# A change to a kernel

A Trainium2 kernel in raw Bass. Each change is traced through the code before it is run; then its result is given, and at the end why.

## The inputs

From the reference program:

~~~python
D_MODEL = 2048
BATCH = 1
SEQ = 256
DEPTH = 1
CHUNK = 64
Q_BLOCK = 128
HEAD_DIM = 128
N_HEADS = 4
BRANCH_W = N_HEADS * HEAD_DIM
N_BRANCH = 3
LEFT_CHUNKS = 8
BAND = (LEFT_CHUNKS + 1) * CHUNK
MAX_REL = 128
N_REL = 2 * MAX_REL + 1
QKVG_COLS = N_BRANCH * 4 * BRANCH_W
IN_COLS = QKVG_COLS + N_HEADS + N_BRANCH * D_MODEL
EPS = 1e-6
NEG = -1e30
CTX_LEN = 256
GRID_W = 64
N_DIR = 2
MIX_WIDTH = D_MODEL
GLA_HEADS = 4
GLA_WIDTH = MIX_WIDTH // 2
GLA_DV = GLA_WIDTH // GLA_HEADS
GLA_DK = GLA_DV // 2
GLA_LR = 16
GLA_NORMALIZER = 16.0
MLSTM_HEADS = 4
MLSTM_WIDTH = MIX_WIDTH - GLA_WIDTH
MLSTM_DV = MLSTM_WIDTH // MLSTM_HEADS
MLSTM_DK = MLSTM_DV // 2
D_FF = 128 * ((8 * D_MODEL // 3 + 127) // 128)
CONV_K = 3
PROJ_SIZES = (GLA_HEADS * GLA_DK, GLA_HEADS * GLA_DK, GLA_WIDTH, GLA_WIDTH, GLA_LR,
              MLSTM_HEADS * MLSTM_DK, MLSTM_HEADS * MLSTM_DK, MLSTM_WIDTH, MLSTM_WIDTH,
              N_DIR * 2 * MLSTM_HEADS)
PROJ_WIDTH = sum(PROJ_SIZES)
def setup_inputs(seed=0):
    out = dict(first_inputs(seed))
    for name, value in second_inputs(seed + 1).items():
        if name != "x":
            out[name + "_2"] = value
    return out
def setup_inputs(seed=0):
    import zlib
    import numpy as np
    out = dict(_drawn_inputs(seed))
    spreads = {}
    factors = {'norm_g': 5.242,
     'b_f': 51.096,
     'b_gate': 8.0,
     'qk_norm_g': 8.0,
     'b_mod_2': 18.256,
     'gla_g_norm_2': 26.152,
     'mlstm_g_norm_2': 200.0,
     'conv_b_2': 64.0,
     'ctx_2': 4.028,
     'c_ctx_2': 3.323,
     'g_norm1_2': 6.475,
     'g_norm2_2': 8.0,
     'gla_w_lr_2': 3.074,
     'gla_b_lr_2': 8.0}
    for name, (base, spread) in spreads.items():
        noise = np.random.default_rng([zlib.crc32(name.encode()), seed]).standard_normal(out[name].shape)
        drawn = base * np.exp(spread * noise) if base else spread * noise
        out[name] = __import__('jax').numpy.asarray(drawn.astype(out[name].dtype))
    for name, factor in factors.items():
        out[name] = (out[name] * factor).astype(out[name].dtype)
    return out
~~~

## The kernel

This version passes the check below. Parts that the changes do not touch are left out, as marked.

~~~python
import concourse.bass as bass
from concourse import mybir
import numpy as np
F32 = mybir.dt.float32
F32R = mybir.dt.float32r
I32 = mybir.dt.int32
ROOT_BITS = 0x5F3759DF
ALU = mybir.AluOpType
ACT = mybir.ActivationFunctionType
AX_X = mybir.AxisListType.X
P = 128
T = 256
RT = T // P
D = 2048
KC = D // P
NBLK = 512
UK = 2
SLOTS = 4
BU = KC // UK
HD = 128
HEADS = 4
BW = HEADS * HD
# ... lines 23 to 29 left out
FCH = FF // P
GDV = 256
NORMALIZER = 16.0
DC = D // NBLK
# ... lines 34 to 43 left out
U_FFN = U_OUT2 + DC * BU
FB = 22
U_DOWN = U_FFN + FB * BU
DU = (FCH + 1) // UK
# ... lines 48 to 110 left out
PE_MODS = 8
SUMS = 8
SUM_W = 2 * NBLK
PAIR_SUMS = (2, 3)
def mod_places():
    after, loads, copies = {}, {}, {}
# ... lines 117 to 154 left out
def build(nc, a):
# ... lines 156 to 164 left out
    cs = at("cs", [P, KC, 32], F32, 93.5)
    mrow = at("mrow", [P, NBLK], F32, 95.5)
    mraw = at("mraw", [P, SLOTS, UK, NBLK], F32, 97.5)
    x_sb = at("x_sb", [P, RT, D], F32, 113.5)
# ... lines 169 to 179 left out
    sg = at("sg", [P, RT, NBLK], F32, 193.5)
# ... lines 181 to 190 left out
    gbias = at("gbias", [P, 1], F32, 206.5)
    stat = at("stat", [P, 64], F32, 206.625)
# ... lines 193 to 202 left out
    xres = at("xres", [P, RT, D], F32, 161.5)
# ... lines 204 to 233 left out
    gtb = at("gtb", [P, D], F32, 129.5)
    gtr = at("gtr", [2, D], F32, 137.5)
    tmp_dn = at("tmp_dn", [P, RT, NBLK], F32, 191.5)
# ... lines 237 to 245 left out
    x2_sb = at("x2_sb", [P, RT, D], F32, 48)
    squares = at("squares", [P, RT, NBLK], F32, 195.5)
    gt2b = at("gt2b", [P, D], F32, 64)
    gfin = at("gfin", [P, D], F32, 72)
# ... lines 250 to 253 left out
    gemm_ps = nc.alloc_psum_tensor("gemm_ps", [P, 2, RT, NBLK], F32)
    ps = nc.alloc_psum_tensor("ps", [P, 4, NBLK], F32)
    pA, pB, pC, pD = (ps[:, i] for i in range(4))
# ... lines 257 to 263 left out
    def S(name):
        if name not in sems:
            sems[name] = nc.alloc_semaphore(name)
        return sems[name]
# ... lines 268 to 275 left out
    evac_act, evac_dve = S("evac_act"), S("evac_dve")
# ... lines 277 to 284 left out
    xv = a["x"].rearrange("o (r p) d -> p (o r) d", p=P)
    QKVG_COLS = NBR * 4 * BW
    GATE0 = QKVG_COLS + HEADS
    with nc.Block() as block:
        @block.sync
        def _(sp):
            def unit(q, slot, src):
                if not (isinstance(q, int) and q == 0):
                    sp.wait_ge(lo_done, 4 * q + slot + 1 - SLOTS)
                sp.dma_start(raw[:, slot, 0:src.shape[1], 0:src.shape[2]], src).then_inc(raw_in[slot], 16)
            def mod_unit(m, i):
                if not (isinstance(m, int) and 2 * m + i // SLOTS == 0):
                    sp.wait_ge(mod_used, BU * m + i + 1 - SLOTS)
                sp.dma_start(mraw[:, i % SLOTS], w_mod[:, UK * i:UK * i + UK, bass.ds(m * NBLK, NBLK)]).then_inc(mod_in[i % SLOTS], 16)
            def sum_unit(n, j):
                if isinstance(n, int) and 16 * n + j < SLOTS:
                    sp.wait_ge(mod_used, BU * (PE_MODS - 1) + 4 + j + 1)
                else:
                    sp.wait_ge(sum_used, 16 * n + j + 1 - SLOTS)
                src = w_mod[:, j, bass.ds(PE_MODS * NBLK + n * SUM_W, SUM_W)]
                sp.dma_start(mraw[:, j % SLOTS].rearrange("p k c -> p (k c)"), src).then_inc(mod_in[j % SLOTS], 16)
# ... lines 306 to 311 left out
            def fetches(block):
                def of(i):
                    for unit_of in MOD_LOADS.get((block, i), ()):
                        mod_unit(unit_of // BU, unit_of % BU)
# ... lines 316 to 321 stand in the diff
            sp.dma_start(vrows[48:52, :], a["qk_norm_g"].rearrange("o g p -> (o g) p")).then_inc(S("vec_in"), 16)
            sp.dma_start(vrows[52:54, :], a["gla_g_norm_2"].rearrange("o (j p) -> (o j) p", p=P)).then_inc(S("vec_in"), 16)
            sp.dma_start(vrows[54:56, :], a["mlstm_g_norm_2"].rearrange("o (j p) -> (o j) p", p=P)).then_inc(S("vec_in"), 16)
# ... lines 325 to 332 stand in the diff
                unit(i // SLOTS, i % SLOTS, w_in[:, UK * i:UK * i + UK, 0:NBLK])
            sp.dma_start(fl[:, 0, 0:HEADS], a["b_f"][0].partition_broadcast(P)).then_inc(S("wf_in"), 16)
            sp.wait_ge(S("wf_zero"), 1)
            sp.dma_start(wf[:, :, 0:HEADS], w_in[:, :, QKVG_COLS:GATE0]).then_inc(S("wf_in"), 16)
            sp.wait_ge(S("rel_ext"), 1)
            sp.dma_start(ext_d, rel_ext).then_inc(S("rel_out"), 16)
# ... lines 339 to 341 left out
            sp.wait_ge(S("rel_out"), 16)
            diagonals = bass.AP(tensor=ext_d.tensor, offset=1, ap=[[1, P], [384, HEADS], [1, T]])
            sp.dma_start(relb[:], diagonals).then_inc(S("rel_in"), 16)
# ... lines 345 to 347 left out
            for g in range(DC):
                if g:
                    sp.wait_ge(brow_set, g)
                sp.dma_start(bsrc[:, :], bg[0, g * NBLK:(g + 1) * NBLK].partition_broadcast(2)).then_inc(brow_in, 16)
# ... lines 352 to 356 left out
            with sp.Fori(0, DC // 2) as n:
                for c2 in range(2):
                    c = 2 * n + c2
                    for j in range(2):
                        sp.wait_ge(brow_set, DC + 2 * c + j)
                        sp.dma_start(bsrc[:, :], bg[0, bass.ds((j + 1) * D + c * NBLK, NBLK)].partition_broadcast(2)).then_inc(brow_in, 16)
# ... lines 363 to 381 left out
            def ffn_units(q, f, n):
                for i in range(BU):
                    slot = i % SLOTS
                    sp.wait_ge(lo_done, 4 * q + i + 1 - SLOTS)
                    dst = raw[:, slot, :, 0:2 * n].rearrange("p k (s c) -> p k s c", s=2)
                    for s in range(2):
                        sp.dma_start(dst[:, :, s], w_up2[:, UK * i:UK * i + UK, s, bass.ds(f, n)]).then_inc(raw_in[slot], 16)
            with sp.Fori(0, FB - 1) as i:
                ffn_units(U_FFN // SLOTS + 2 * i, T * i, T)
            ffn_units(U_FFN // SLOTS + 2 * (FB - 1), T * (FB - 1), P)
            with sp.Fori(0, DC // 2) as i:
                for k in range(2):
                    for u in range(DU):
                        s = DU * k + u
                        q = U_DOWN // SLOTS + 2 * DU // SLOTS * i + s // SLOTS
# ... lines 397 to 404 stand in the diff
        def _(pool):
            with pool.Fori(0, PE_MODS) as m:
                pool.wait_ge(mod_evac, m + 1)
                for g in range(4):
                    pool.dma_start(mod_d[g, :, bass.ds(m * NBLK, NBLK)], mrow[32 * g:32 * g + 2, :]).then_inc(mod_out, 16)
                pool.wait_ge(mod_out, 64 * (m + 1))
            def sum_store(lo, hi):
                for n in range(lo, hi):
                    pool.wait_ge(mod_evac, PE_MODS + n + 1)
                    for half in range(2):
                        col = PE_MODS * NBLK + n * SUM_W + half * NBLK
                        pool.dma_start(mod_d[0, 0:1, col:col + NBLK], mrow[32 * half:32 * half + 1, :]).then_inc(mod_out, 16)
                    pool.wait_ge(mod_out, 64 * PE_MODS + 32 * (n + 1))
            sum_store(0, 4)
            pool.wait_ge(evac_dve, 12)
            pool.dma_start(xres[:], xv).then_inc(S("xres_in"), 16)
            for r in range(2):
                for v in range(2):
                    for g in range(4):
                        at_row = 64 * v + 16 * g
                        pool.dma_start(mvr[at_row:at_row + 16, r], mod_d[g, r, v * D:(v + 1) * D].rearrange("(j p) -> j p", p=P)).then_inc(S("mvr_in"), 16)
            pool.dma_start(mvb[:, :], a["b_mod_2"][0, 0:2 * D].rearrange("(j p) -> j p", p=P)).then_inc(S("mvr_in"), 16)
# ... lines 427 to 434 left out
            pool.wait_ge(evac_dve, 16)
            pool.dma_start(x1_d, xres[:]).then_inc(S("x1_out"), 16)
# ... lines 437 to 442 left out
            pool.dma_start(gtr[0:1], mod_d[0, 0:1, 2 * D:3 * D]).then_inc(S("gtr_in"), 16)
            pool.dma_start(gtr[1:2], a["b_mod_2"][:, 2 * D:3 * D]).then_inc(S("gtr_in"), 16)
            pool.dma_start(xres[:], x1_d).then_inc(S("xres_in2"), 16)
            pool.dma_start(mvr[0:32, 0], mod_d[0, 0, 3 * D:5 * D].rearrange("(j p) -> j p", p=P)).then_inc(S("mvr_in2"), 16)
            pool.dma_start(mvb[:, :], a["b_mod_2"][0, 3 * D:5 * D].rearrange("(j p) -> j p", p=P)).then_inc(S("mvr_in2"), 16)
# ... lines 448 to 453 left out
            pool.wait_ge(evac_dve, 20)
            pool.dma_start(x2_d, xres[:]).then_inc(S("x2_out"), 16)
            pool.wait_ge(S("x2_out"), 16)
            pool.wait_ge(used, U_DOWN)
            pool.dma_start(x2_sb[:], x2_d).then_inc(S("x2_in"), 16)
            pool.dma_start(gfin[:], a["g_final_2"].partition_broadcast(P)).then_inc(S("x2_in"), 16)
            pool.wait_ge(S("f_fv"), FB)
            pool.dma_start(gtr2[0:1], mod_d[0, 0:1, 5 * D:6 * D]).then_inc(S("gtr2_in"), 16)
            pool.dma_start(gtr2[1:2], a["b_mod_2"][:, 5 * D:6 * D]).then_inc(S("gtr2_in"), 16)
        @block.scalar
        def _(act):
# ... lines 465 to 469 left out
            def split(q, slot, ffn=False):
# ... lines 471 to 473 left out
                act.activation(w_hi[:, slot], raw[:, slot], ACT.Copy).then_inc(hi_done, 1)
            def splits(q, lo, hi, ffn=False):
                for i in range(lo, hi):
                    split(q + i // SLOTS, i % SLOTS, ffn)
            def turned(use, g):
                G = BU * tr_use[use] + g
                act.wait_ge(S("tr_val"), G + 1)
                act.activation(a_hi[:, UK * g:UK * g + UK], tmpT[:, g % 2], ACT.Copy).then_inc(S("tr_hi"), 1)
            def head(r, h, i):
                hh = HEADS * r + h
                src = br[r % 2]
                if i == (5 if hh == 0 else 4):
# ... lines 486 to 489 left out
                    act.activation(qkgT[:, 1], pA[:, T:2 * T], ACT.Copy if r == 2 else ACT.Identity,
                                   scale=ks).then_inc(S("h_qkT"), 1)
                if i == (6 if r < 2 else 5):
                    if r < 2:
                        act.wait_ge(S("h_mx"), 4 * r + h + 1)
                        for rt in range(RT):
                            n = P * (rt + 1)
                            ins = act.activation(probs[:, rt, 0:n], pC[:, rt * T:rt * T + n], ACT.Exp,
                                                 bias=stat[:, 16 + rt:17 + rt], accum_out=stat[:, 20 + rt:21 + rt])
                        ins.then_inc(S("h_exp"), 1)
                    else:
                        act.wait_ge(S("h_L"), hh + 1)
                        me(act.activation(zwork[:, 0], pC[:, 0:3 * P], ACT.Abs))
                        me(act.activation(zwork[:, 0], zwork[:, 0], ACT.Exp, scale=-1.0))
                        act.activation(zwork[:, 0], zwork[:, 0], ACT.Ln, bias=1.0).then_inc(S("h_sp"), 1)
                if i == 8 and r == 2:
                    act.wait_ge(S("h_R"), h + 1)
                    act.activation(probsT[:, :], pC[:, 0:3 * P], ACT.Exp).then_inc(S("h_PTs"), 1)
                if i == 9:
# ... lines 509 to 523 stand in the diff
                    me(act.activation(fl[:, 3:5, 0:HEADS], fl[:, 1:3, 0:HEADS], ACT.Abs))
                    me(act.activation(fl[:, 3:5, 0:HEADS], fl[:, 3:5, 0:HEADS], ACT.Exp, scale=-1.0))
                    act.activation(fl[:, 3:5, 0:HEADS], fl[:, 3:5, 0:HEADS], ACT.Ln, bias=1.0).then_inc(S("f_sp"), 1)
            def bias_row(n, row_used):
# ... lines 528 to 530 left out
                act.activation(brow[0:2, :], bsrc[:, :], ACT.Identity, scale=stat[0:2, 46:47]).then_inc(brow_hi, 1)
            for seg in range(4):
                for b in range(4):
                    B = 4 * seg + b
                    if seg == 3:
                        bias_row(b, U_GATE0 + BU * (b - 1) + 6)
                    for i in range(2, 10):
# ... lines 538 to 543 stand in the diff
                            forget_gates(B, i)
                    act.wait_ge(used, BU * (B + 1))
                    if seg < 3:
                        act.activation(br[seg % 2][:, :, b * BW:(b + 1) * BW], gemm_ps[:, B % 2],
                                       ACT.Silu if b == 3 else ACT.Copy).then_inc(evac_act, 1)
                    else:
                        act.activation(xn[:, :, b * NBLK:(b + 1) * NBLK], gemm_ps[:, B % 2],
                                       ACT.Sigmoid).then_inc(evac_act, 1)
            splits(U_UP0 // SLOTS, 2, UPU * DC + 2)
            with act.Fori(0, DC) as c:
                q = U_PAIRS // SLOTS + 2 * PAIR // SLOTS * c
                for j in range(2):
                    bias_row(DC + 2 * c + j, U_PAIRS + 2 * PAIR * c + (6 if j else 6 - PAIR))
                    splits(q, PAIR * j + 2, PAIR * j + BU + 2)
                    act.wait_ge(used, U_PAIRS + 2 * PAIR * c + PAIR * j + BU)
                    act.wait_ge(evac_dve, DC + 2 * c + j)
                    act.activation(sg[:], gemm_ps[:, 0], ACT.Sigmoid).then_inc(evac_act, 1)
                    splits(q, PAIR * j + BU + 2, PAIR * j + PAIR + 2)
            def sums(src, rt):
# ... lines 563 to 578 stand in the diff
                return act.activation(out, out, ACT.Ln, bias=1.0)
            for c in range(DC):
                for i in range(2, 10):
                    if c == 0:
                        turned("merged", i - 2)
                    splits(U_OUT // SLOTS + 2 * c, i, i + 1)
                    if c == 1 and i in (4, 7):
                        if i == 4:
                            act.wait_ge(S("ctx_in"), 16)
                            act.wait_ge(evac_dve, 12)
# ... lines 589 to 591 left out
            for cb in range(6):
                for i in range(2, 10):
                    splits(U_CTX // SLOTS + 2 * cb, i, i + 1)
                    if cb == 5:
                        turned("x1", i - 2)
                    if cb == 1 and i in (3, 6):
                        act.wait_ge(evac_dve, 16)
                        sums(xres, (i - 3) // 3)
                act.wait_ge(used, U_CTX + BU * (cb + 1))
                dst = cm if cb < 3 else cg
                act.activation(dst[:, :, cb % 3 * NBLK:(cb % 3 + 1) * NBLK], gemm_ps[:, (B_CTX + cb) % 2], ACT.Copy).then_inc(evac_act, 1)
            pre = sx[:, 0:2].rearrange("p a b -> p (a b)").rearrange("p (t d g h) -> p t d g h", t=4, d=2, g=2)
            sp8 = sx[:, 2].rearrange("p (t d h) -> p t d h", t=4, d=2)
            def step(s):
# ... lines 606 to 612 left out
                if s == 20:
                    act.wait_ge(S("m_FM"), 1)
                    act.activation(sx[:, 6, 0:16], sx[:, 5, 0:16], ACT.Exp, scale=-1.0).then_inc(S("m_em"), 1)
# ... lines 616 to 627 left out
                if 34 <= s < 62:
                    h, i = (s - 34) // 7, (s - 34) % 7 + 2
                    if i == 2:
                        act.wait_ge(S("m_T"), h + 1)
                        act.activation(mkT[:, :], pA, ACT.Copy, scale=SCALE).then_inc(S("m_kT"), 1)
                    if i in (5, 7):
                        act.wait_ge(S("m_arg"), 2 * h + (i == 7) + 1)
                        act.activation(mpT[:, :], mpT[:, :], ACT.Exp, scale=-1.0).then_inc(S("m_exp"), 1)
# ... lines 636 to 638 left out
                if s == 62:
                    act.wait_ge(S("g_S"), 1)
                    act.activation(state[:, 0].rearrange("p h v -> p (h v)"), ps[:, 0:2].rearrange("p a b -> p (a b)"),
                                   ACT.Copy).then_inc(S("g_state"), 1)
# ... lines 643 to 651 left out
                if s in (73, 81, 89, 98):
                    h = (73, 81, 89, 98).index(s)
                    act.wait_ge(S("g_o"), 4 * h + 4)
                    act.activation(y[:, :, h * GDV:(h + 1) * GDV], pD.rearrange("p (r v) -> p r v", r=RT),
                                   ACT.Copy).then_inc(S("g_y"), 1)
            def head_squares(g, summed):
                for rt in range(RT):
                    me(act.activation(hsq[:, rt], y[:, rt, g * GDV:(g + 1) * GDV], ACT.Square,
                                      accum_out=sx[:, 8, 8 * rt + g:8 * rt + g + 1]))
                act.activation(stat[:, 40:41], gbias[:, 0:1], ACT.Copy).then_inc(summed, 1)
# ... lines 662 to 666 left out
            def gla_consume(k):
                gc, j = k // 2, k % 2
                h, c = gc // 4, gc % 4
                if j == 0 and gc and c % 2 == 0:
                    act.activation(sc[:, 2], take()[:, 0:P], ACT.Copy).then_inc(S("g_free"), 1)
                if k == 32:
                    return
                if j == 0 and c == 0:
                    bank = take()
# ... lines 676 to 678 left out
                    act.activation(gqT[:, 1], bank[:, T:2 * T], ACT.Copy).then_inc(S("g_free"), 1)
                if j == 0:
                    bank = take()
# ... lines 682 to 684 left out
                    act.activation(fq[:, gc % 2], bank[:, P:2 * P], ACT.Exp).then_inc(S("g_free"), 1)
                bank = take()
                if k >= 2:
                    act.wait_ge(S("g_sc"), k - 1)
                act.activation(ek[:, k % 2].rearrange("p l t -> p (l t)"), bank, ACT.Exp).then_inc(S("g_free"), 1)
            for xb in range(12):
# ... lines 691 to 694 left out
                at_col = ((xb + 2) % 4 if xb >= 8 else xb % 4) * NBLK
                dst = (xm, xg, gates)[xb // 4][:, :, at_col:at_col + NBLK]
                if xb == 0:
                    act.wait_ge(S("x1_out"), 16)
                act.activation(dst, gemm_ps[:, (B_X + xb) % 2],
                               ACT.Copy if xb < 8 else ACT.Sigmoid if xb < 10 else ACT.Silu).then_inc(evac_act, 1)
            for c in range(DC):
                for i in range(2, 10):
                    if c == 0:
                        turned("y", i - 2)
                    splits(U_OUT2 // SLOTS + 2 * c, i, i + 1)
                    if c == 0:
                        step(96 + i)
                    if c and i == 5:
                        act.wait_ge(evac_dve, 16 + c)
                        squares_of(c - 1, xres, lambda rt: y[:, rt, (c - 1) * NBLK:c * NBLK])
                    n = 8 * c + i - 8
# ... lines 712 to 720 stand in the diff
                    act.activation(sil[:, 0:finish], acc[:, 0:finish], ACT.Silu).then_inc(S("f_sil"), 1)
                if i == 5 and finish:
                    act.wait_ge(S("f_fv"), b - 1)
                    act.activation(ft_hi[:, bass.ds((b - 2) * 2, finish)], fv[:, 0:finish], ACT.Copy).then_inc(S("f_hi"), 1)
                if i == 6 and start:
                    act.wait_ge(S("f_T"), b)
                    src = pA[:, 0:start * T].rearrange("p (f y x) -> p f y x", f=start, y=4)
                    for f in range(start):
                        ins = act.activation(gp[:, f, 1:5, 1:65], src[:, f], ACT.Copy)
                    me(ins)
                    for f in range(start):
                        fc = (b - 1) * 2 + f
                        ins = act.activation(acc[:, f].rearrange("p (y x) -> p y x", y=4), gp[:, f, 0:4, 0:64], ACT.Identity,
                                             scale=cw[:, bass.ds(fc, 1)], bias=cw[:, bass.ds(9 * FCH + fc, 1)])
                    ins.then_inc(S("f_tap0"), 1)
            def ffn_block(b, par, start=2, finish=2):
# ... lines 737 to 744 left out
                act.activation(ub[:, par], gemm_ps[:, par], ACT.Copy).then_inc(evac_act, 1)
# ... lines 746 to 756 left out
            for i in range(2, 10):
                splits(U_DOWN // SLOTS, i, i + 1)
                ffn_hook(22, i, 0, 1, 2)
            for i in range(2, 10):
                splits(U_DOWN // SLOTS + 2, i, i + 1)
                ffn_hook(23, i, 1, 0, 1)
            splits(U_DOWN // SLOTS, 18, DU + 2)
            act.wait_ge(S("gt_ps"), DC + 1)
            act.activation(gt2b[:, :], ps[:].rearrange("p a b -> p (a b)"), ACT.Copy, scale=-1.0).then_inc(S("gt_in"), 1)
            splits(U_DOWN // SLOTS, DU + 2, DU + 4)
            for c in range(DC):
                if 0 < c < DC - 1:
# ... lines 769 to 777 stand in the diff
            def split(q, slot):
                dve.wait_ge(hi_done, 4 * q + slot + 1)
                dve.tensor_tensor(w_lo[:, slot], raw[:, slot], w_hi[:, slot].bitcast(F32), ALU.subtract).then_inc(lo_done, 1)
            def splits(q, lo, hi):
                for i in range(lo, hi):
                    split(q + i // SLOTS, i % SLOTS)
            def inverse_root(ss, r, mean_of, t, u):
                me(dve.tensor_scalar(t, ss, 1.0 / mean_of, EPS, ALU.mult, ALU.add))
                me(dve.tensor_scalar(r.bitcast(I32), t.bitcast(I32), 1, None, ALU.logical_shift_right))
                me(dve.tensor_scalar(r.bitcast(I32), r.bitcast(I32), -1.0, float(ROOT_BITS), ALU.mult, ALU.add))
                me(dve.tensor_scalar(t, t, -0.5, None, ALU.mult))
                for _ in range(3):
                    me(dve.tensor_tensor(u, r, r, ALU.mult))
                    me(dve.tensor_tensor(u, u, t, ALU.mult))
                    me(dve.scalar_tensor_tensor(out=r, in0=u, scalar=1.5, in1=r, op0=ALU.add, op1=ALU.mult))
            def turned(use, g, scale=None, bias=None):
# ... lines 794 to 797 left out
                bank = ps[:, g % 2]
                if scale is None:
                    dve.tensor_copy(tmpT[:, g % 2].rearrange("p a b -> p (a b)"), bank).then_inc(S("tr_val"), 1)
                else:
                    for k in range(UK):
                        kc = UK * g + k
                        b = bias[:, kc:kc + 1] if bias is not None else None
                        ins = dve.tensor_scalar(tmpT[:, g % 2, k], bank[:, k * T:(k + 1) * T], scale[:, kc:kc + 1], b,
                                                ALU.mult, ALU.add if bias is not None else ALU.bypass)
                    ins.then_inc(S("tr_val"), 1)
            def turned_rest(use, g):
# ... lines 809 to 814 stand in the diff
                    ins = dve.tensor_scalar(diag[:, rt], ident, stat[:, 34 + rt:35 + rt], None, ALU.mult)
                ins.then_inc(S("diag_set"), 1)
            def q_and_k(hh):
                h = hh % HEADS
                return br[hh // HEADS % 2][:, :, 0:2 * BW].rearrange("p r (t c) -> p r t c", t=2)[:, :, :, h * HD:(h + 1) * HD]
            def normed(n):
                inverse_root(stat[:, 0:4], stat[:, 4:8], HD, stat[:, 8:12], stat[:, 12:16])
                for rt in range(RT):
                    for t in range(2):
                        c = 2 * rt + t
                        ins = dve.tensor_scalar(qkn[:, rt, t], q_and_k(n)[:, rt, t], stat[:, 4 + c:5 + c], None, ALU.mult)
                ins.then_inc(S("h_pre"), 1)
            def head(r, h, i):
# ... lines 828 to 844 left out
                if i == 6 and r < 2:
                    dve.wait_ge(S("h_L"), hh + 1)
                    if r < 2:
# ... lines 848 to 850 left out
                        dve.tensor_scalar(stat[:, 16:18], stat[:, 18:20], -1.0, None, ALU.mult).then_inc(S("h_mx"), 1)
                if i == (7 if r < 2 else 6):
# ... lines 853 to 859 left out
                    else:
# ... lines 861 to 863 left out
                        dve.tensor_tensor(zwork[:, 1], zwork[:, 1], C("strict"), ALU.mult).then_inc(S("h_p"), 1)
# ... lines 865 to 867 left out
                if i == 9:
# ... lines 869 to 871 left out
                    dve.tensor_tensor(yT[:, :], pB[:, 0:T], qkgT[:, 2], ALU.mult).then_inc(S("h_y"), 1)
# ... lines 873 to 945 left out
            for seg in range(4):
                for b in range(4):
                    B = 4 * seg + b
# ... lines 949 to 960 left out
            for c in range(DC):
                splits(U_UP0 // SLOTS, UPU * c + 2, UPU * c + 4)
                dve.wait_ge(used, U_UP0 + UPU * (c + 1))
                cols = slice(c * NBLK, (c + 1) * NBLK)
# ... lines 965 to 997 left out
            def modulation_vectors():
# ... lines 999 to 1001 left out
                for j in range(2):
                    for kc in range(4):
                        at_col = 8 * (1 - j) + 2 * kc
# ... lines 1005 to 1053 left out
            def step(s):
# ... lines 1055 to 1094 left out
                if 23 <= s < 31:
# ... lines 1096 to 1098 left out
                    dst = y[:, t, 2 * BW + d * BW:2 * BW + (d + 1) * BW] if t < 2 else la[:, t - 2, d]
# ... lines 1100 to 1106 left out
                if 34 <= s < 62:
# ... lines 1108 to 1122 left out
                    if i in (5, 7):
# ... lines 1124 to 1126 left out
                        for n, (t, lo, hi) in enumerate(tiles[d]):
                            at0 = 2 * P * n
                            dst = mpT[:, at0:at0 + hi - lo]
# ... lines 1130 to 1132 left out
                        for q in (a0, a1):
                            dst = mpT[:, q * P:(q + 1) * P]
                            ins = dve.tensor_tensor(dst, dst, C("le" if d else "ge"), ALU.mult)
                        ins.then_inc(S("m_s"), 1)
                    if i == 8:
# ... lines 1138 to 1144 left out
                        for d in range(2):
                            for rt in range(RT):
                                dst = y[:, rt, D // 2 + h * GDV:D // 2 + (h + 1) * GDV]
                                src = (pD, pA)[d][:, rt * GDV:(rt + 1) * GDV]
# ... lines 1149 to 1179 left out
            def gated(g):
                cols = slice(g * GDV, (g + 1) * GDV)
# ... lines 1182 to 1186 left out
            def gla_mult(k):
# ... lines 1188 to 1192 left out
                if j == 0:
                    dve.wait_ge(S("g_free"), base_turn + 1)
                    dve.tensor_tensor(cr[:, rt], cr[:, rt], q if d != rt else kk, ALU.mult)
                    dve.tensor_tensor(fq[:, gc % 2], fq[:, gc % 2], q, ALU.mult).then_inc(S("g_f"), 1)
# ... lines 1197 to 1200 left out
                dve.tensor_tensor(ek[:, k % 2], ek[:, k % 2], bc(q, 4), ALU.mult).then_inc(S("g_mult"), 1)
            def gla_mask(k):
# ... lines 1203 to 1209 left out
                dve.tensor_tensor(masked[:], pC.rearrange("p (l t) -> p l t", l=4), lpair[:, d, 4 * j:4 * j + 4],
                                  ALU.mult).then_inc(S("g_masked"), 1)
# ... lines 1212 to 1219 left out
            for xb in range(12):
                for i in range(2, 10):
                    splits(U_X // SLOTS + 2 * xb, i, i + 1)
                    modulation(B_X + xb, i)
                    step(8 * xb + i)
            for c in range(DC):
                for i in range(2, 10):
# ... lines 1227 to 1229 left out
                    splits(U_OUT2 // SLOTS + 2 * c, i, i + 1)
                    if c == 0:
                        step(96 + i)
                    if c == 1 and i == 7:
                        dve.wait_ge(S("mv_ps"), 2)
                        mod_vectors(pC[:, 0:32], 124, vec[:, 32:48], pC[:, P:P + 32], parts=1)
                        dve.engine_nop().then_inc(S("mv_done"), 1)
                dve.wait_ge(S("gt_in"), c + 1)
# ... lines 1238 to 1243 stand in the diff
                me(ins)
# ... lines 1245 to 1251 stand in the diff
                    dve.wait_ge(S("f_sil"), b - 1)
                    dve.tensor_tensor(fv[:, 0:finish], sil[:, 0:finish], pB[:, 0:finish * T].rearrange("p (f t) -> p f t", f=finish),
                                      ALU.mult).then_inc(S("f_fv"), 1)
                if i == 6 and finish:
# ... lines 1256 to 1292 left out
            for i in range(2, 10):
                splits(U_DOWN // SLOTS, i, i + 1)
                ffn_hook(22, i, 0, 1, 2)
            for i in range(2, 10):
# ... lines 1297 to 1319 stand in the diff
                        halfway=None, turning=None, turned=None,
                        turning_next=None):
                if turning:
                    turned = turning[0]
# ... lines 1324 to 1354 left out
            def mod_group(m, half):
                if half == 0 and not (isinstance(m, int) and m == 0):
                    pe.wait_ge(mod_evac, m)
                for slot in range(SLOTS):
                    pe.wait_ge(mod_in[slot], 16 * (2 * m + half + 1))
# ... lines 1360 to 1410 left out
            def head(r, h, u):
                hh = HEADS * r + h
                src = br[r % 2]
# ... lines 1414 to 1469 left out
                if u == 6:
                    pe.wait_ge(S("h_PTs"), hh + 1)
                    pe.wait_ge(S("h_gT"), hh + 1)
                    v = src[:, :, 2 * BW + h * HD:2 * BW + (h + 1) * HD]
                    pe.matmul(pB[:, 0:T], v[:, 0], probsT[:, 0:T], start=True, stop=False)
                    pe.matmul(pB[:, P:T], v[:, 1], probsT[:, T:3 * P], start=False, stop=True).then_inc(S("h_O"), 1)
# ... lines 1476 to 1481 stand in the diff
                if (B, u) == (2, 1):
                    pe.wait_ge(S("f_copied"), 1)
                    stacked(fparts).then_inc(S("f_ps"), 1)
                if (B, u) == (3, 1):
                    pe.wait_ge(S("f_log"), 1)
                    lf = [fl[:, 5 + rt, 0:HEADS] for rt in range(RT)]
                    crow = pC[0:HEADS, 0:T]
                    pe.matmul(crow[:, 0:P], lf[0], C("neg_pre_in"), start=True, stop=True)
                    pe.matmul(crow[:, P:T], lf[0], C("neg_all"), start=True, stop=False)
                    pe.matmul(crow[:, P:T], lf[1], C("neg_pre_in"), start=False, stop=True).then_inc(S("f_c"), 1)
# ... lines 1492 to 1498 stand in the diff
                    B = 4 * seg + b
                    if B >= 2:
                        pe.wait_ge(evac_act, B - 1)
                    def after(u):
                        if seg:
                            head(seg - 1, b, u)
                        else:
                            forget_gates(B, u)
                        if seg == 3 and u == 4:
                            add_row(b, B % 2)
                        modulation(B, u)
                    product(BU * B, 0, B % 2, a_hi, a_lo, BU, after=after,
                            turning=("x", x_sb, True, 0) if B == 0 else None)
            pe.wait_ge(S("h_ylo"), NBR * HEADS)
            for c in range(DC):
                B = B_UP0 + c
                if c < 2:
                    pe.wait_ge(evac_act, B - 1)
                else:
                    pe.wait_ge(evac_dve, c - 1)
                product(U_UP0 + UPU * c, UPU * c, B % 2, ys_hi, ys_lo, UPU)
            pe.wait_ge(evac_dve, DC)
            with pe.Fori(0, DC // 2) as n:
                for c2 in range(2):
                    c = 2 * n + c2
                    for j in range(2):
# ... lines 1525 to 1532 left out
                        pe.wait_ge(evac_dve, DC + 2 * c + j)
                        product(u0 + BU, PAIR * j + BU, 1, ys_hi, ys_lo, UPU, chunk0=4 * (j + 1))
            pe.wait_ge(evac_dve, 12)
            for c in range(DC):
                pe.wait_ge(evac_dve, 12 + c - 1 if c else 12)
# ... lines 1538 to 1557 left out
            for cb in range(6):
                if cb < 2:
                    pe.wait_ge(evac_dve, 15 + cb)
# ... lines 1561 to 1574 left out
            def step(s):
# ... lines 1576 to 1614 left out
                if 28 <= s < 32:
# ... lines 1616 to 1620 left out
                    bank = (pC, pA)[m % 2]
# ... lines 1622 to 1691 left out
            def gla_fill(k):
# ... lines 1693 to 1701 left out
                if j == 0 and c == 0:
# ... lines 1703 to 1705 left out
                    bank = give()
# ... lines 1707 to 1711 left out
                if j == 0:
                    bank = give()
# ... lines 1714 to 1721 left out
                bank = give()
# ... lines 1723 to 1856 left out
~~~

## The check

Each version is built for the chip and then run in the instruction-level simulator with its race detector on. The run must end, and the outputs must be finite and agree with the reference within bounds. A version can fail by a data race, a semaphore race, a deadlock, NaN or inf, wrong values, a read of memory that it has not written, or a refusal by the build. The simulator fills memory that was never written with NaN and refuses most reads of bytes that still belong to an earlier tile.

## Change 1, to the kernel above

~~~diff
--- before.py
+++ after.py
@@ -316,6 +316,8 @@
                     for row in SUM_LOADS.get((block, i), ()):
                         sum_unit(row // 16, row % 16)
                 return of
+            for rt in range(RT):
+                sp.dma_start(x_sb[:, rt], xv[:, rt]).then_inc(S(f"x_in{rt}"), 16)
             sp.dma_start(cst[:, 0:P], a["const"][:, 0:P]).then_inc(S("ident_in"), 16)
             for i, name in enumerate(("norm_g", "g_norm1_2", "g_norm2_2")):
                 sp.dma_start(vrows[16 * i:16 * i + 16, :], a[name].rearrange("o (j p) -> (o j) p", p=P)).then_inc(S("vec_in"), 16)
@@ -325,8 +327,6 @@
             sp.dma_start(vrows[56:72, :], a["c_2"].rearrange("o (j p) -> (o j) p", p=P)).then_inc(S("vec_in"), 16)
             sp.dma_start(vrows[72:88, :], a["c_ctx_2"].rearrange("(j p) -> j p", p=P)).then_inc(S("vec_in"), 16)
             sp.dma_start(rrows[0:HEADS, 0:2 * MAX_REL + 1], a["rel_bias"].rearrange("o h m -> (o h) m")).then_inc(S("vec_in"), 16)
-            for rt in range(RT):
-                sp.dma_start(x_sb[:, rt], xv[:, rt]).then_inc(S(f"x_in{rt}"), 16)
             units(w_in, 0, 0, count=SLOTS)
             sp.dma_start(cst[:, P:], a["const"][:, P:]).then_inc(S("const_in"), 16)
             for i in range(SLOTS, BU):
@@ -397,8 +397,11 @@
                         rows = w_dn[:, UK * u:min(UK * u + UK, FCH), bass.ds((2 * i + k) * NBLK, NBLK)]
                         unit(q, s % SLOTS, rows)
             for n in range(4):
-                sp.wait_ge(S("out_done"), n + 1)
                 rt, cols = n // 2, slice(n % 2 * D // 2, (n % 2 + 1) * D // 2)
+                if n % 2 == 0:
+                    sp.wait_ge(S("out_left"), rt + 1)
+                else:
+                    sp.wait_ge(S("out_right"), 2 * (rt + 1))
                 sp.dma_start(out_v[:, rt, cols], x2_sb[:, rt, cols]).then_inc(S("out_in"), 16)
             sp.wait_ge(S("out_in"), 64)
         @block.gpsimd
@@ -509,15 +512,17 @@
                     act.wait_ge(S("h_y"), hh + 1)
                     act.activation(ys_hi[:, hh], yT[:, :], ACT.Copy).then_inc(S("h_yhi"), 1)
             act.wait_ge(S("eps_set"), 1)
+            me(act.activation(stat[:, 41:42], gbias[:, 0:1], ACT.Square))
             for rt in range(RT):
                 act.wait_ge(S(f"x_in{rt}"), 16)
                 act.activation(br[0][:, rt], x_sb[:, rt], ACT.Square, accum_out=stat[:, 32 + rt:33 + rt])
             act.activation(stat[:, 40:41], gbias[:, 0:1], ACT.Copy).then_inc(S("n_ss"), 1)
-            act.wait_ge(S("cs_zero"), 1)
-            for r in range(2):
-                ins = act.activation(cs[:, :, r], pC[:, 56 + 16 * r:72 + 16 * r], ACT.Silu)
-            ins.then_inc(S("cs_set"), 1)
             splits(0, 0, 2)
+            def condition():
+                act.wait_ge(S("cs_zero"), 1)
+                for r in range(2):
+                    ins = act.activation(cs[:, :, r], pC[:, 56 + 16 * r:72 + 16 * r], ACT.Silu)
+                ins.then_inc(S("cs_set"), 1)
             def forget_gates(B, i):
                 if (B, i) == (2, 6):
                     act.wait_ge(S("f_val"), 1)
@@ -538,6 +543,8 @@
                         if B == 0:
                             turned("x", i - 2)
                         splits(2 * B, i, i + 1)
+                        if (B, i) == (0, 6):
+                            condition()
                         if seg:
                             head(seg - 1, b, i)
                         else:
@@ -563,16 +570,21 @@
                 act.activation(xn[:, rt], src[:, rt], ACT.Square, accum_out=stat[:, 32 + rt:33 + rt])
                 if rt == RT - 1:
                     act.activation(stat[:, 40:41], gbias[:, 0:1], ACT.Copy).then_inc(S("n_ss"), 1)
+            sq_done = [0]
+            def square_of(c, rt, src, junk):
+                at_col = 48 + DC * rt + c
+                sq_done[0] += 1
+                act.activation(junk(rt), src[:, rt, c * NBLK:(c + 1) * NBLK], ACT.Square,
+                               accum_out=stat[:, at_col:at_col + 1]).then_inc(S("sq_done"), 1)
+                act.wait_ge(S("sq_done"), sq_done[0])
             def squares_of(c, src, junk):
                 for rt in range(RT):
-                    at_col = 48 + DC * rt + c
-                    ins = act.activation(junk(rt), src[:, rt, c * NBLK:(c + 1) * NBLK], ACT.Square, accum_out=stat[:, at_col:at_col + 1])
-                me(ins)
-            def sum_of_parts():
-                for rt in range(RT):
-                    ins = act.activation(stat[:, 56 + DC * rt:56 + DC * (rt + 1)], stat[:, 48 + DC * rt:48 + DC * (rt + 1)], ACT.Copy,
-                                         accum_out=stat[:, 32 + rt:33 + rt])
-                ins.then_inc(S("n_ss"), 1)
+                    square_of(c, rt, src, junk)
+            def last_squares(src, junk, nth):
+                act.wait_ge(S("tile_in"), nth)
+                square_of(DC - 1, 0, src, junk)
+                act.wait_ge(evac_dve, 20 if nth == 1 else 20 + DC)
+                square_of(DC - 1, 1, src, junk)
             def log_sigmoid_part(out, src):
                 me(act.activation(out, src, ACT.Abs))
                 me(act.activation(out, out, ACT.Exp, scale=-1.0))
@@ -712,9 +724,7 @@
                     if 0 <= n < DC:
                         act.wait_ge(S("gt_ps"), n + 1)
                         act.activation(gtb[:, n * NBLK:(n + 1) * NBLK], pC, ACT.Copy, scale=-1.0).then_inc(S("gt_in"), 1)
-            act.wait_ge(evac_dve, 20)
-            squares_of(DC - 1, xres, lambda rt: y[:, rt, (DC - 1) * NBLK:DC * NBLK])
-            sum_of_parts()
+            last_squares(xres, lambda rt: y[:, rt, (DC - 1) * NBLK:DC * NBLK], 1)
             def ffn_hook(b, i, par, start, finish):
                 if i == 3 and finish:
                     act.wait_ge(S("f_acc"), b - 1)
@@ -769,9 +779,14 @@
                     splits(U_DOWN // SLOTS, DU * c + 4, DU * (c + 1) + 4)
                 if c == DC - 2:
                     splits(U_DOWN // SLOTS, DU * (c + 1) + 4, DC * DU)
-                act.wait_ge(evac_dve, 21 + c)
-                squares_of(c, x2_sb, lambda rt: squares[:, rt])
-            sum_of_parts()
+                if c < DC - 1:
+                    act.wait_ge(evac_dve, 21 + c)
+                    squares_of(c, x2_sb, lambda rt: squares[:, rt])
+            last_squares(x2_sb, lambda rt: squares[:, rt], 2)
+            act.wait_ge(S("root_out"), 1)
+            for rt in range(RT):
+                act.activation(x2_sb[:, rt, 0:D // 2], x2_sb[:, rt, 0:D // 2], ACT.Identity,
+                               scale=stat[:, 34 + rt:35 + rt]).then_inc(S("out_left"), 1)
         @block.vector
         def _(dve):
             me = Count(dve, S("dve_own"))
@@ -809,6 +824,15 @@
                 dve.wait_ge(S("tr_hi"), BU * tr_use[use] + g + 1)
                 dve.tensor_tensor(a_lo[:, UK * g:UK * g + UK], tmpT[:, g % 2],
                                   a_hi[:, UK * g:UK * g + UK].bitcast(F32), ALU.subtract).then_inc(S("tr_lo"), 1)
+            def sum_of_parts(nth):
+                dve.wait_ge(S("sq_done"), 2 * DC * nth)
+                me(dve.tensor_reduce(stat[:, 32:34], stat[:, 48:56].rearrange("p (r c) -> p r c", r=RT), AX_X, ALU.add))
+            def last_block(dst, bank, gate, tmp):
+                cols = slice((DC - 1) * NBLK, D)
+                for rt in range(RT):
+                    me(dve.tensor_tensor(tmp[:, rt], gemm_ps[:, bank, rt], gate[:, cols], ALU.mult))
+                    ins = dve.tensor_tensor(dst[:, rt, cols], dst[:, rt, cols], tmp[:, rt], ALU.add)
+                    ins.then_inc(evac_dve if rt else S("tile_in"), 1)
             def diagonals():
                 inverse_root(stat[:, 32:34], stat[:, 34:36], D, stat[:, 36:38], stat[:, 38:40])
                 for rt in range(RT):
@@ -1238,6 +1262,9 @@
                 if c == 0:
                     dve.wait_ge(S("xres_in2"), 16)
                 dve.wait_ge(used, U_OUT2 + BU * (c + 1))
+                if c == DC - 1:
+                    last_block(xres, c % 2, gtb, sg)
+                    continue
                 cols = slice(c * NBLK, (c + 1) * NBLK)
                 for rt in range(RT):
                     ins = dve.tensor_tensor(sg[:, rt], gemm_ps[:, c % 2, rt], gtb[:, cols], ALU.mult)
@@ -1245,7 +1272,7 @@
                 dve.tensor_tensor(xres[:, :, cols], xres[:, :, cols], sg[:], ALU.add).then_inc(evac_dve, 1)
             dve.wait_ge(S("cw_ps"), 1)
             dve.tensor_copy(cw[:, :], pC[:, 0:10 * FCH]).then_inc(S("gp_zero"), 1)
-            dve.wait_ge(S("n_ss"), 4)
+            sum_of_parts(1)
             diagonals()
             def ffn_hook(b, i, par, start, finish):
                 if i == 4 and finish:
@@ -1297,23 +1324,35 @@
                 splits(U_DOWN // SLOTS + 2, i, i + 1)
                 ffn_hook(23, i, 1, 0, 1)
             for c in range(DC):
-                splits(U_DOWN // SLOTS, 18 if c == 0 else DU * c + 2, min(DU * (c + 1) + 2, DC * DU))
+                if c:
+                    splits(U_DOWN // SLOTS, DU * c + 2, DU * c + 10)
+                    done = slice((c - 1) * NBLK, c * NBLK)
+                    dve.wait_ge(S("sq_done"), 2 * DC + 2 * c)
+                    for rt in range(RT):
+                        dve.tensor_tensor(x2_sb[:, rt, done], x2_sb[:, rt, done], gfin[:, done], ALU.mult).then_inc(S("g_done"), 1)
+                splits(U_DOWN // SLOTS, 18 if c == 0 else DU * c + 10, min(DU * (c + 1) + 2, DC * DU))
                 if c == 0:
                     dve.wait_ge(S("gt_in"), DC + 1)
                     dve.wait_ge(S("x2_in"), 32)
                 dve.wait_ge(used, U_DOWN + DU * (c + 1))
+                if c == DC - 1:
+                    last_block(x2_sb, c % 2, gt2b, tmp_dn)
+                    continue
                 cols = slice(c * NBLK, (c + 1) * NBLK)
                 for rt in range(RT):
                     ins = dve.tensor_tensor(tmp_dn[:, rt], gemm_ps[:, c % 2, rt], gt2b[:, cols], ALU.mult)
                 me(ins)
                 dve.tensor_tensor(x2_sb[:, :, cols], x2_sb[:, :, cols], tmp_dn[:], ALU.add).then_inc(evac_dve, 1)
-            dve.wait_ge(S("n_ss"), 5)
+            sum_of_parts(2)
+            dve.wait_ge(S("g_done"), 2 * (DC - 1))
             inverse_root(stat[:, 32:34], stat[:, 34:36], D, stat[:, 36:38], stat[:, 38:40])
+            dve.engine_nop().then_inc(S("root_out"), 1)
             for rt in range(RT):
-                for half in range(2):
-                    cols = slice(half * D // 2, (half + 1) * D // 2)
-                    dve.scalar_tensor_tensor(out=x2_sb[:, rt, cols], in0=x2_sb[:, rt, cols], scalar=stat[:, 34 + rt:35 + rt],
-                                             in1=gfin[:, cols], op0=ALU.mult, op1=ALU.mult).then_inc(S("out_done"), 1)
+                third, last = slice(2 * NBLK, 3 * NBLK), slice(3 * NBLK, D)
+                root = stat[:, 34 + rt:35 + rt]
+                dve.tensor_scalar(x2_sb[:, rt, third], x2_sb[:, rt, third], root, None, ALU.mult).then_inc(S("out_right"), 1)
+                dve.scalar_tensor_tensor(out=x2_sb[:, rt, last], in0=x2_sb[:, rt, last], scalar=root,
+                                         in1=gfin[:, last], op0=ALU.mult, op1=ALU.mult).then_inc(S("out_right"), 1)
         @block.tensor
         def _(pe):
             def product(u0, slot0, bank, hi, lo, units, chunk0=0, after=None, chunks=None, n=NBLK,
@@ -1476,6 +1515,7 @@
             def forget_gates(B, u):
                 if (B, u) == (0, 7):
                     pe.wait_ge(S("const_in"), 16)
+                    pe.wait_ge(S("cs_set"), 1)
                 if (B, u) == (1, 7):
                     pe.wait_ge(S("wf_in"), 32)
                     narrow_product(wf).then_inc(S("f_parts"), 1)
@@ -1492,7 +1532,6 @@
             pe.wait_ge(S("ident_in"), 16)
             pe.wait_ge(S("vec_in"), 144)
             pe.transpose(pC[:, 0:88], vrows[0:88, :], ident[0:88, 0:88]).then_inc(S("n_vecT"), 1)
-            pe.wait_ge(S("cs_set"), 1)
             pe.wait_ge(S("diag_set"), 1)
             for seg in range(4):
                 for b in range(4):
~~~

### Trace

1. Hunks in order.
 - SP: the two `x_sb` loads (`x_in0`, `x_in1`) move to the front of the queue.
 - SP tail: output stores wait on `out_left` and `out_right` in place of `out_done`.
 - ACT start: a Square into `stat[:, 41:42]`. The Silu block writing `cs` from `pC[:, 56:88]` becomes `condition()`, called at (B, i) = (0, 6).
 - ACT sums: `square_of` counts `sq_done`. `last_squares` waits on `tile_in` and `evac_dve`. `sum_of_parts` leaves ACT, and with it `n_ss` 4 and 5.
 - ACT tail: block 3 of each square pass goes through `last_squares`. ACT scales the left half of `x2_sb` (`out_left`).
 - DVE: `sum_of_parts(nth)` reduces `stat[:, 48:56]` to `stat[:, 32:34]`. `last_block` handles c = 3 of OUT2 (`sg`) and DOWN (`tmp_dn`).
 - DVE DOWN loop: for c > 0 the splits are cut in two, with a wait on `sq_done` and a multiply by `gfin` (`g_done`) between.
 - DVE tail: `root_out`, then the right half of `x2_sb` (`out_right`).
 - PE: the wait on `cs_set` moves from before the first product to (0, 7).

2. Moved `x_sb` loads. Their semaphores are unchanged, and ACT still waits `S(f"x_in{rt}")` at 16 before reading each half. Loading earlier on an idle buffer takes away no wait that is printed.

3. `cs_set`. Could PE overwrite `pC` before ACT's Silu, now later, has read it? The B = 0 transposes go to `ps[:, g % 2]`, which is pA and pB, and the products go to `gemm_ps`. The printed `forget_gates` work in PE begins at (1, 7), past the new wait at (0, 7). `after(u)` calls `forget_gates` ahead of `modulation`, so modulation from u = 7 on sees `cs` set. Whether modulation has work before u = 7 lies in the left-out `mod_places`. Liveness: ACT reaches i = 6 needing only transposes 0 to 4 and earlier units, so PE's wait at u = 7 is met.

4. The first Square writes column 41 of `stat`, a [P, 1] operand on ACT in SBUF, after `eps_set`. No printed line reads column 41.

5. Counts of the first square pass. OUT2 c = 1, 2, 3 squares blocks 0, 1, 2, giving `sq_done` 6. `last_squares(..., 1)` waits `tile_in` 1, squares (3, 0), waits `evac_dve` 20, squares (3, 1): total 8. DVE waits `2 * DC * nth` = 8. `last_block` raises `tile_in` once and `evac_dve` once, so 20 is still reached. The columns `48 + DC * rt + c` match the (r, c) view, and the output is [P, 2]. The rt = 0 add carries no `evac_dve`, but DVE is a strict FIFO per the Trainium skill's TensorE page, and the next `me` waits on a later instruction. These counts agree.

6. Counts of the second pass. `evac_dve` goes 21, 22, 23 for c = 0 to 2 and 24 from `last_block`; ACT waits `20 + DC` = 24. `sq_done` goes 10, 12, 14, then 16. `g_done` totals 6 = `2 * (DC - 1)`. The in-place multiply by `gfin` follows `x2_in` 32, waited at c = 0. Its read of the block DVE just wrote is ordered through ACT's `evac_dve` wait and `sq_done`. The numbers balance, so the question left is the order in which each queue reaches them.

7. Sizes: FF = `D_FF` = 128 * ((5461 + 127) // 128) = 128 * 43, so FCH = 43 and DU = 22; units of DOWN run 0 to 87 over `SLOTS` = 4. ACT has split 0 to 25 before its loop. In the loop:
 - c = 0: wait 21, squares 0 (`sq_done` 10).
 - c = 1: splits 26 to 47, wait 22, squares 1 (12).
 - c = 2: splits 48 to 69, then, because `c == DC - 2`, splits 70 to 87, and only then wait 23 and squares 2 (14).

8. DVE against that.
 - c = 0: lo-splits through 23, `evac_dve` 21.
 - c = 1: lo-splits 24 to 31, waits `sq_done` 10. ACT's squares 0 come ahead of its split of 26, so this is met. Then 32 to 45, and 22.
 - c = 2: lo-splits 46 to 53, waits 12. ACT's squares 1 precede its split of 48, so this is met. Then 54 to 67, and 23.
 - c = 3: lo-splits 68 to 75, then `dve.wait_ge(S("sq_done"), 2 * DC + 2 * c)` = 14.

9. Can ACT reach squares 2 while DVE stands there? ACT must first hi-split through 87. SP loads a raw slot only after `sp.wait_ge(lo_done, 4 * q + slot + 1 - SLOTS)`. For unit 80 (i = 1, k = 1, u = 14: s = 36, q = U_DOWN/4 + 11 + 9, slot 0) that is `lo_done` ≥ U_DOWN + 77. DVE has finished units 0 to 75, so `lo_done` is U_DOWN + 76. Units 76 to 79 can be loaded; unit 80 cannot, since its slot 0 still holds unit 76, which DVE splits only after the wait. ACT's wait for the load is in left-out lines of `split`, yet `w_hi` cannot be made from a unit that SP has not fetched, and `raw_in` exists for that order.

10. Could another instruction break the ring? Only DVE's `split` raises `lo_done`, and only `square_of` raises `sq_done`. The DVE queue is in order, so unit 76's split cannot pass the wait. PE also needs `lo_done` to go on, so `used` gives no way out. The ring: DVE waits for ACT's squares 2; ACT waits for the raw data of unit 80; SP waits for DVE's split of unit 76. In the earlier code DVE split all of c = 3 without waiting for ACT's squares, so nothing closed the ring.

11. Tail, briefly. `root_out` comes after `inverse_root`, whose last instruction is under `me`. `out_left` counts 1, 2 and `out_right` counts 2, 4, matching SP's waits. Left and right columns are disjoint. None of this is reached.

12. Weighing: the ring in DOWN's last block depends on counts alone, not on timing, so it occurs on every schedule. No earlier certain fault shows; the unseen modulation placement is the only earlier doubt. The forecast is that the run stops with DVE, ACT and SP waiting on one another.

Verdict before the run: it deadlocks (chance of passing: 4 in 100).

### Result

The version deadlocked.

~~~text
DeadlockException: Deadlock detected!
simulate(): machine quiescent with 52 timeline(s) still parked — deadlock:
  core 0 I-17505: parked on SemWait { wait: SyncWait { sync_type: semaphore, id: 117, ant_name: Some("lo_done"), wait_mode: sem_ge_imm, wait_value: Some(677), wait_reg: None }, receive_overhead_ns: 29 }
  core 0 I-1752
~~~

## Trying a fix

Steps 9 and 10 found this ring. The message's `lo_done` 677 is U_DOWN + 77, the count that step 9 gives for unit 80, so U_DOWN is likely 600; its second timeline is cut. ACT's squares of block 2 must precede its splits 70 to 87.

~~~diff
--- before.py
+++ after.py
@@ -778,6 +778,6 @@
                 if 0 < c < DC - 1:
                     splits(U_DOWN // SLOTS, DU * c + 4, DU * (c + 1) + 4)
-                if c == DC - 2:
-                    splits(U_DOWN // SLOTS, DU * (c + 1) + 4, DC * DU)
+                if c == DC - 1:
+                    splits(U_DOWN // SLOTS, DU * c + 4, DC * DU)
                 if c < DC - 1:
                     act.wait_ge(evac_dve, 21 + c)
~~~

ACT now squares block 2 after split 69. DVE's `evac_dve` 23 needs splits only through 67 and PE's 66 units, so that wait is met. `sq_done` then reaches 14 before DVE needs it, and ACT goes on with 70 to 87 ahead of `last_squares`. No count or buffer changes. The tail, never reached before, may hide a race, but its counts balance and each handover has a semaphore. Chance of passing: 88 in 100.

The patched version passed the check.

The pass confirms that no ring is left and that the unreached tail is clean in the simulator; the version was not run on a chip. The patch cures the fault and keeps the change. It gives up ACT's splitting of 70 to 87 ahead of squares 2. "must precede its splits 70 to 87" is too broad: only 80 to 87 have to follow. DVE's wait could instead stand after its last splits.

## Why change 1 failed

A wait can be met only if the work that signals it needs nothing queued behind the wait. The four slots, the in-order queues and the counts in the code decide this. Before the change, DVE split all of c = 3 with no wait on the squares, so `lo_done` kept rising while ACT split 70 to 87. A chip would hang too: the Trainium skill's page on debugging hangs lists unsatisfiable semaphore waits as a usual cause.

The trace in hindsight. The forecast before the first run was right, and steps 7 to 10 decided it. Step 9 rested on ACT's left-out wait for the load, and the results bear it out. Step 3's doubt about modulation before u = 7 lies in left-out lines; the patched version keeps that moved wait and passes, which settles it for the simulator. Step 2's idle `x_sb` was likewise unprinted and passes there.

To carry over. When a wait on another engine's later work is put between slot-freeing splits, compare how far ahead that engine must split before it signals with the number of slots the stopped engine leaves free.
